# A change to a kernel

A Trainium2 kernel in Tile. Each change is traced through the code before it is run; then its result is given, and at the end why.

## The inputs

From the reference program:

~~~python
D_MODEL = 1024
BATCH = 1
SEQ = 2048
DEPTH = 1
DEC_BATCH = 1
DEC_SEQ = 512
PAST_LEN = 128
HEAD_DIM = 64
A_HEADS = 8
A_WIDTH = A_HEADS * HEAD_DIM
B_HEADS = 4
B_QK_WIDTH = 2 * B_HEADS * HEAD_DIM
B_WIDTH = B_HEADS * 2 * HEAD_DIM
D_MIX = A_WIDTH + B_WIDTH
IN_SPLITS = (A_WIDTH, A_WIDTH, A_WIDTH, A_WIDTH, B_QK_WIDTH, B_QK_WIDTH, B_WIDTH, B_WIDTH)
D_IN_PROJ = A_WIDTH * 4 + B_QK_WIDTH * 2 + B_WIDTH * 2
DILATED_PATTERNS = ((128, 1), (512, 4), (2048, 16))
BAND_BLOCK = 64
DENSE_Q_BLOCK = 128
ROPE_THETA = 500000.0
ROPE_DIM = HEAD_DIM // 4
NORM_EPS = 1e-6
MASK_VALUE = -1e30
kernel_name = "hybrid_dilated_diff_encoder"
_drawn_inputs = setup_inputs
def setup_inputs(seed: int = 0) -> dict:
    key = jax.random.key(seed)
    ks = jax.random.split(key, 16)
    f32 = jnp.float32
    return {
        "x_prompt": jax.random.normal(ks[0], (BATCH, SEQ, D_MODEL), f32),
        "x_sample": jax.random.normal(ks[1], (DEC_BATCH, DEC_SEQ, D_MODEL), f32),
        "c_prompt": jax.random.normal(ks[2], (BATCH, D_MODEL), f32),
        "c_sample": jax.random.normal(ks[3], (DEC_BATCH, D_MODEL), f32),
        "w_in": jax.random.normal(ks[4], (DEPTH, D_MODEL, D_IN_PROJ), f32) * D_MODEL ** -0.5,
        "w_out": jax.random.normal(ks[5], (DEPTH, D_MIX, D_MODEL), f32) * D_MIX ** -0.5,
        "g_pre": 1.0 + 0.02 * jax.random.normal(ks[6], (DEPTH, D_MODEL), f32),
        "g_post": 1.0 + 0.02 * jax.random.normal(ks[7], (DEPTH, D_MODEL), f32),
        "w_ada": jax.random.normal(ks[8], (DEPTH, D_MODEL, 3 * D_MODEL), f32) * (0.5 * D_MODEL ** -0.5),
        "b_ada": 0.01 * jax.random.normal(ks[9], (DEPTH, 3 * D_MODEL), f32),
        "lam_q1": 0.1 * jax.random.normal(ks[10], (DEPTH, HEAD_DIM), f32),
        "lam_k1": 0.1 * jax.random.normal(ks[11], (DEPTH, HEAD_DIM), f32),
        "lam_q2": 0.1 * jax.random.normal(ks[12], (DEPTH, HEAD_DIM), f32),
        "lam_k2": 0.1 * jax.random.normal(ks[13], (DEPTH, HEAD_DIM), f32),
        "g_sub": 1.0 + 0.02 * jax.random.normal(ks[14], (DEPTH, 2 * HEAD_DIM), f32),
    }
def setup_inputs(seed=0):
    import zlib
    import numpy as np
    out = dict(_drawn_inputs(seed))
    spreads = {}
    factors = {'g_pre': 6.734,
     'g_post': 8.0,
     'b_ada': 3.918,
     'lam_q1': 8.0,
     'lam_q2': 3.569,
     'g_sub': 8.0}
    for name, (base, spread) in spreads.items():
        noise = np.random.default_rng([zlib.crc32(name.encode()), seed]).standard_normal(out[name].shape)
        drawn = base * np.exp(spread * noise) if base else spread * noise
        out[name] = __import__('jax').numpy.asarray(drawn.astype(out[name].dtype))
    for name, factor in factors.items():
        out[name] = (out[name] * factor).astype(out[name].dtype)
    return out
~~~

## The kernel

This version passes the check below.

~~~python
import math
from contextlib import ExitStack
import concourse.bass as bass
import concourse.tile as tile
from concourse import mybir
from concourse._compat import with_exitstack
F32 = mybir.dt.float32
F32R = mybir.dt.float32r
F16 = mybir.dt.float16
BF16 = mybir.dt.bfloat16
I32 = mybir.dt.int32
AF = mybir.ActivationFunctionType
ALU = mybir.AluOpType
AX = mybir.AxisListType
PSUM = bass.MemoryType.PSUM
DRAM = bass.MemoryType.DRAM
P = 128
D = 1024
KT = 8
EPS = 1e-6
BIG = 2.0 ** 60
LN2 = math.log(2.0)
OFF = [1, 0, 0]
MCF = [2.5, 2.5]
MCA = [1, 1]
PPB, HLB, WPB, HB = 5, 4, 4, 2
AQ = 1
LEAD = [0, 0, 0, 0]
OPC = [0, 20, 24, 24, 30]
ORDER = (0, 4, 1, 5, 2, 6, 3, 7)
@with_exitstack
def hybrid_kernel(ctx, tc, x_p, x_s, w_in, w_ada, w_out, cvec, cols, lamv, gsub,
                  tab, m23, m1, ident, out_p, out_s):
    nc = tc.nc
    X = {"p": x_p, "s": x_s}
    OUT = {"p": out_p, "s": out_s}
    SQ = {r: X[r].shape[0] for r in "ps"}
    NSB = {r: SQ[r] // 512 for r in "ps"}
    TAB0 = {"p": 0, "s": SQ["p"] // P}
    RI = {"p": 0, "s": 1}
    ROWS = {r: NSB[r] > 1 for r in "ps"}
    SMAX = max(SQ.values())
    NU = len(ORDER)
    NTM = SMAX // P
    const = ctx.enter_context(tc.tile_pool(name="const", bufs=1))
    big = ctx.enter_context(tc.tile_pool(name="big", bufs=1))
    kv = ctx.enter_context(tc.tile_pool(name="kv", bufs=2))
    qp = ctx.enter_context(tc.tile_pool(name="qp", bufs=2))
    ev = ctx.enter_context(tc.tile_pool(name="ev", bufs=2))
    pp = ctx.enter_context(tc.tile_pool(name="pp", bufs=PPB))
    hl = ctx.enter_context(tc.tile_pool(name="hl", bufs=HLB))
    at = ctx.enter_context(tc.tile_pool(name="at", bufs=1))
    tn = ctx.enter_context(tc.tile_pool(name="tn", bufs=6))
    stack_wp = ctx.enter_context(ExitStack())
    wp = stack_wp.enter_context(tc.tile_pool(name="wp", bufs=WPB))
    dr = ctx.enter_context(tc.tile_pool(name="dr", bufs=1, space=DRAM))
    at_buf = at.tile([P, 12288], F16, tag="at", name="at")
    at_n = {3: 0, 2: 0}
    def at_pair(n, *dims):
        i = at_n[n]
        at_n[n] = (i + 1) % n
        w = 12288 // n // 2
        out = []
        for x in range(2):
            t = at_buf[:, (2 * i + x) * w:(2 * i + x) * w + math.prod(dims)]
            names = "abc"[:len(dims)]
            out.append(t.rearrange(f"p ({' '.join(names)}) -> p {' '.join(names)}",
                                   **dict(zip(names[1:], dims[1:]))))
        return out
    PS = {}
    def psum(sw, sc, pj, pv):
        if PS:
            PS["stack"].close()
        st = PS["stack"] = ctx.enter_context(ExitStack())
        PS["w"] = sw
        for tag, n in (("sc", sc), ("pj", pj), ("pv", pv)):
            PS[tag] = st.enter_context(tc.tile_pool(name=f"ps_{tag}{sw}", bufs=n, space=PSUM))
    def PT(shape, tag):
        return T(PS[tag], shape, F32, tag)
    psum(512, 3, 3, 2)
    uid = [0]
    def nm(s):
        uid[0] += 1
        return f"{s}_{uid[0]}"
    RARE = ("p2", "g2", "g3", "G", "E", "S", "mg", "ag")
    def T(pool, shape, dt, tag, **kw):
        if tag in RARE:
            kw = {"bufs": 2}
        return pool.tile(shape, dt, tag=tag, name=nm(tag), **kw)
    def C(shape, dt, name):
        return const.tile(shape, dt, tag=name, name=name)
    mm = nc.tensor.matmul
    act = nc.scalar.activation
    V = nc.vector
    def smul(out, in_, s):
        V.tensor_scalar_mul(out, in_, s)
    id_sb = C([P, P], F32, "id_sb")
    nc.sync.dma_start(id_sb, ident)
    cc = C([P, KT, 2], F32, "cc")
    nc.sync.dma_start(cc, cvec)
    cols_sb = C([P, 42], F32, "cols")
    nc.sync.dma_start(cols_sb, cols)
    tab_sb = C([P, tab.shape[1], 32], F32, "tab_sb")
    nc.sync.dma_start(tab_sb, tab)
    gsub_sb = C([P, 1], F32, "gsub_sb")
    nc.sync.dma_start(gsub_sb, gsub)
    lam_sb = T(hl, [P, 4, 64], F32, "hl")
    nc.sync.dma_start(lam_sb, lamv.partition_broadcast(P))
    EPS_T = EPS
    mhalf = C([P, 1], F32, "mhalf")
    nc.gpsimd.memset(mhalf, -0.5)
    h_dram = {(r, c): dr.tile([P, 2, KT, 512], F16, tag=f"h{r}{c}", name=f"h{r}{c}")
              for r in "ps" for c in range(NSB[r])}
    y_dram = {r: [dr.tile([P, KT, 512], F32, tag=f"y{r}{c}", name=f"y{r}{c}") for c in range(NSB[r])]
              for r in "ps"}
    gg_dram = dr.tile([KT, 2, P], F32, tag="gg", name="gg")
    vb = {r: [dr.tile([4, SQ[r] // 4 + 32, 256], F16, tag=f"vb{r}{i}", name=f"vb{r}{i}") for i in range(2)]
          for r in "ps"}
    lt = T(pp, [P, 64], F32, "pp")
    ld = C([P, 2], F32, "ld")
    for i in range(2):
        V.tensor_tensor_reduce(lt, lam_sb[:, 2 * i, :], lam_sb[:, 2 * i + 1, :], 1.0, 0.0,
                               ALU.mult, ALU.add, ld[:, i:i + 1])
    le = C([P, 2], F32, "le")
    act(le, ld, AF.Exp)
    lam = C([P, 1], F32, "lam")
    V.scalar_tensor_tensor(lam, le[:, 0:1], 0.8 - 0.6, le[:, 1:2], op0=ALU.add, op1=ALU.subtract)
    nlam = C([P, 1], F32, "nlam")
    smul(nlam, lam, -1.0)
    lp1 = C([P, 1], F32, "lp1")
    V.scalar_tensor_tensor(lp1, lam, 0.0, nlam, op0=ALU.add, op1=ALU.max)
    V.tensor_scalar_add(lp1, lp1, 1.0)
    sigc = C([P, 1], F32, "sigc")
    V.reciprocal(sigc, lp1)
    smul(sigc, sigc, 2.0 ** 13)
    def pow2(e_out, inv_out, src, name):
        g = T(tn, [P, 1], F32, "p2")
        V.tensor_scalar_max(g, src, 1e-30)
        V.tensor_scalar(e_out.bitcast(I32), g.bitcast(I32), 0x7F800000, None, op0=ALU.bitwise_and)
        V.tensor_scalar(inv_out.bitcast(I32), e_out.bitcast(I32), 0x7F800000, None, op0=ALU.bitwise_xor)
    one_sb = C([1, P], F32, "one_sb")
    nc.gpsimd.memset(one_sb, 1.0)
    def allmax(col, tag="pv"):
        tp = PT([P, 512], tag)
        nc.tensor.transpose(tp[0:1, 0:P], col, id_sb)
        m = T(tn, [1, 1], F32, "am1")
        V.reduce_max(m, tp[0:1, 0:P], axis=AX.X)
        bc = PT([P, 512], tag)
        mm(bc[:, 0:1], lhsT=one_sb, rhs=m, start=True, stop=True)
        return bc[:, 0:1]
    RAW = {}
    def raw_load(n):
        raw = T(big, [P, KT, 512], F32, "raw", bufs=1)
        nc.sync.dma_start(raw, w_in[ORDER[n]])
        RAW[n] = raw
    th = C([P, KT, 2], F32, "cth")
    act(th, cc, AF.Tanh, scale=0.5)
    smul(cc, cc, 0.5)
    V.scalar_tensor_tensor(cc, th, 1.0, cc, op0=ALU.add, op1=ALU.mult)
    def silu_c():
        scp = T(ev, [P, KT, 32], F32, "tk")
        nc.gpsimd.memset(scp, 0.0)
        nc.gpsimd.tensor_copy(scp[:, :, 0:2], cc)
        return scp
    def ada(ps, wa, scp, b0):
        pr = PT([P, 512], "pj")
        for half in range(2):
            for t in range(4):
                mm(pr[32 * t:32 * t + 32, :], lhsT=scp[:, 4 * half + t, :], rhs=wa[4 * half + t],
                   start=half == 0, stop=half == 1)
        md = T(hl, [P, 512], F32, "hl")
        act(md, pr, AF.Copy)
        for q in range(4):
            mm(ps[:, b0 + q, :], lhsT=md[:, q * P:(q + 1) * P], rhs=cols_sb[:, 40:42], start=True, stop=True)
    mod = C([P, 16, 2], F32, "mod")
    gs, sh, ish = {}, {}, {}
    def modulation():
        ps = PT([P, 16, 2], "pv")
        scp = silu_c()
        was = []
        for n in range(4):
            if n < 2:
                t = T(big, [P, KT, 512], F32, "h", bufs=HB)
                halves = t[:, 0:4], t[:, 4:8]
            elif n == 2:
                halves = [T(kv, [P, KT // 2, 512], F32, "K") for _ in range(2)]
            else:
                halves = [T(wp, [P, KT // 2, 512], F32, "w") for _ in range(2)]
            for h, wh in enumerate(halves):
                nc.sync.dma_start(wh, w_ada[n][:, 4 * h:4 * h + 4])
            was.append([wh[:, k, :] for wh in halves for k in range(4)])
        yield
        for n, wa in enumerate(was):
            ada(ps, wa, scp, 4 * n)
        yield
        V.tensor_tensor(mod, ps, cols_sb[:, 0:16, None].to_broadcast([P, 16, 2]), op=ALU.add)
        for r in "ps":
            i = RI[r]
            gs[r] = C([P, KT], F32, f"gs{r}")
            sh[r] = C([P, KT], F32, f"sh{r}")
            ish[r] = C([P, 1], F32, f"ish{r}")
            V.scalar_tensor_tensor(gs[r], mod[:, 8:16, i], 1.0, cols_sb[:, 24:32], op0=ALU.add, op1=ALU.mult)
            g2 = T(tn, [P, 2], F32, "g2")
            V.tensor_reduce(g2[:, 0:1], gs[r], axis=AX.X, op=ALU.max, apply_absolute_value=True)
            V.tensor_reduce(g2[:, 1:2], mod[:, 0:8, i], axis=AX.X, op=ALU.max, apply_absolute_value=True)
            G = T(tn, [P, 1], F32, "G")
            V.tensor_add(G, g2[:, 0:1], g2[:, 1:2])
            E = T(tn, [P, 1], F32, "E")
            S = T(tn, [P, 1], F32, "S")
            pow2(E, S, allmax(G, "pj"), f"h{r}")
            smul(ish[r], E, 2.0 ** -8)
            smul(S, S, 2.0 ** 7)
            smul(sh[r], mod[:, 0:8, i], S)
            smul(gs[r], gs[r], S)
    gcol = C([P, KT, 2], F32, "gcol")
    def gate_half(n):
        wa = T(big, [P, KT, 512], F32, "raw", bufs=1)
        nc.sync.dma_start(wa, w_ada[4 + n])
        yield 0.0
        ps = PT([P, 4, 2], "pv")
        ada(ps, [wa[:, k, :] for k in range(KT)], silu_c(), 0)
        yield 2.5
        f = slice(4 * n, 4 * n + 4)
        V.tensor_tensor(gcol[:, f], ps, cols_sb[:, 16 + 4 * n:20 + 4 * n, None].to_broadcast([P, 4, 2]), op=ALU.add)
        V.tensor_tensor(gcol[:, f], gcol[:, f], cols_sb[:, 32 + 4 * n:36 + 4 * n, None].to_broadcast([P, 4, 2]),
                        op=ALU.mult)
        yield 0.0
        if n == 1:
            gT = PT([16, P], "pv")
            nc.tensor.transpose(gT, gcol.rearrange("p k r -> p (k r)"), id_sb)
            gs16 = T(ev, [16, P], F32, "o")
            act(gs16, gT, AF.Copy)
            nc.sync.dma_start(gg_dram.rearrange("k r i -> (k r) i"), gs16)
        yield 0.0
    isw = C([P, 8], F32, "isw")
    W = {}
    WS = {}
    def raw_scale(n):
        g, raw = ORDER[n], RAW[n]
        mg = T(tn, [P, 8], F32, "mg")
        for q in range(KT):
            V.tensor_reduce(mg[:, q:q + 1], raw[:, q, :], axis=AX.X, op=ALU.max, apply_absolute_value=True)
            yield 0.0
        ag = T(tn, [P, 1], F32, "ag")
        V.reduce_max(ag, mg, axis=AX.X)
        E = T(tn, [P, 1], F32, "E")
        S = C([P, 1], F32, f"wS{g}")
        pow2(E, S, allmax(ag), f"w{g}")
        smul(isw[:, g:g + 1], E, 2.0 ** -13)
        smul(S, S, 2.0 ** 12)
        WS[n] = S
        yield 0.0
    def raw_split(n, i):
        g, raw, S = ORDER[n], RAW[n], WS[n]
        w = T(wp, [P, KT, 2, 256], F16, "w")
        W[g, ("wqg", "wkv")[i]] = w
        for q in range(4):
            src = raw[:, 2 * q:2 * q + 2, 256 * i:256 * i + 256]
            dst = w[:, 2 * q:2 * q + 2]
            act(dst[:, :, 0, :], src, AF.Copy, scale=S)
            V.scalar_tensor_tensor(dst[:, :, 1, :], src, S, dst[:, :, 0, :], op0=ALU.mult, op1=ALU.subtract)
            yield 0.0
    U = {}
    def unit_scalars(r, g):
        u = {}
        s = T(tn, [P, 8], F32, "us", bufs=3)
        iS = s[:, 0:1]
        V.tensor_mul(iS, ish[r], isw[:, g:g + 1])
        u["nsc"] = s[:, 1:2]
        V.tensor_scalar(s[:, 1:2], iS, iS, -(2.0 ** 35), op0=ALU.mult, op1=ALU.mult)
        V.tensor_scalar_min(s[:, 1:2], s[:, 1:2], -(2.0 ** -60))
        u["sc"] = s[:, 2:3]
        smul(s[:, 2:3], s[:, 1:2], -1.0)
        u["hg"] = s[:, 3:4]
        smul(s[:, 3:4], iS, 0.5)
        if g >= 4:
            kap = s[:, 4:5]
            V.tensor_scalar(kap, lp1, iS, 2.0 ** 5, op0=ALU.mult, op1=ALU.mult)
            u["k2"] = s[:, 5:6]
            V.tensor_scalar(s[:, 5:6], kap, kap, 1.0 / 128, op0=ALU.mult, op1=ALU.mult)
            u["kb"] = s[:, 6:7]
            V.tensor_scalar(s[:, 6:7], kap, s[:, 3:4], 1.0 - (0.8 - 0.6), op0=ALU.mult, op1=ALU.mult)
        else:
            u["ca"] = s[:, 4:5]
            V.tensor_scalar(s[:, 4:5], iS, s[:, 3:4], 2.0 ** 4, op0=ALU.mult, op1=ALU.mult)
            rs = s[:, 5:6]
            V.reciprocal(rs, s[:, 2:3])
            smul(s[:, 1:2], s[:, 1:2], 2.0 * LN2)
            m0, m9 = (0, 992) if r == "p" else (480 - 32 * (SQ[r] // P - 1), 480 + SQ[r] // 4)
            mk = T(qp, [P, m9 - m0 + 768], BF16, "mask" + r, bufs=1)
            for src, dst in ((m23[:, m0:m9], mk[:, 0:m9 - m0]), (m1.rearrange("p a b -> p (a b)"), mk[:, m9 - m0:])):
                t = T(pp, [P, 1024], F32, "pp")[:, 0:src.shape[1]]
                nc.sync.dma_start(t, src)
                V.tensor_scalar(dst, t, rs, 0.5, op0=ALU.mult, op1=ALU.mult)
            u["m23"], u["m0"] = mk[:, 0:m9 - m0], m0
            u["m1"] = mk[:, m9 - m0:].rearrange("p (a b) -> p a b", a=3)
        U[r, g].update(u)
    HT = {}
    def rsqrt_mean(ss, scale):
        v = T(tn, [P, 1], F32, "rv")
        V.tensor_scalar(v, ss, scale, EPS, op0=ALU.mult, op1=ALU.add)
        o = T(tn, [P, 1], F32, "ro")
        nc.gpsimd.tensor_tensor(o, v, mhalf, op=ALU.pow)
        return o
    def spill_h(r, c):
        nc.sync.dma_start(h_dram[r, c], HT[r, c])
    def load_h(r, c):
        hT = T(big, [P, 2, KT, 512], F16, "h", bufs=HB)
        for q in range(4):
            nc.sync.dma_start(hT[:, q // 2, 4 * (q % 2):4 * (q % 2) + 4, :],
                              h_dram[r, c][:, q // 2, 4 * (q % 2):4 * (q % 2) + 4, :])
        HT[r, c] = hT
    def norm_x(r, c):
        xv = X[r].rearrange("(c p j) d -> c p j d", p=P, j=4)
        xs = []
        for j in range(4):
            xt = T(pp, [P, D], F32, "pp")
            nc.sync.dma_start(xt, xv[c, :, j, :])
            ss = T(tn, [P, 1], F32, "ss")
            jk = T(hl, [P, D], BF16, "hl")
            act(jk, xt, AF.Square, accum_out=ss)
            smul(xt, xt, rsqrt_mean(ss, 1.0 / D))
            xs.append(xt)
            yield 0.05
        XN[r, c] = xs
    XN = {}
    def make_h(r, c):
        yield from norm_x(r, c)
        xs = XN[r, c]
        hT = T(big, [P, 2, KT, 512], F16, "h", bufs=HB)
        HT[r, c] = hT
        for k in range(KT):
            tp = PT([P, 4, P], "sc")
            for j in range(4):
                nc.tensor.transpose(tp[:, j, :], xs[j][:, k * P:(k + 1) * P], id_sb)
            yield 0.7
            h32 = T(hl, [P, 512], F32, "hl")
            act(h32, tp, AF.Identity, scale=gs[r][:, k:k + 1], bias=sh[r][:, k:k + 1])
            V.tensor_copy(hT[:, 0, k, :], h32)
            V.tensor_sub(hT[:, 1, k, :], h32, hT[:, 0, k, :])
            yield 0.05
        spill_h(r, c)
    def first_h(r):
        for _ in norm_x(r, 0):
            pass
        xs = XN[r, 0]
        xT = [T(kv, [P, 4, 512], F32, "V") for _ in range(2)]
        for j in range(4):
            for h in range(2):
                tp = PT([P, 4, P], "sc")
                for k in range(4):
                    nc.tensor.transpose(tp[:, k, :], xs[j][:, (4 * h + k) * P:(4 * h + k + 1) * P], id_sb)
                act(xT[h][:, :, j * P:(j + 1) * P], tp, AF.Copy)
        yield
        hT = T(big, [P, 2, KT, 512], F16, "h", bufs=HB)
        HT[r, 0] = hT
        for k in range(KT):
            xk = xT[k // 4][:, k % 4, :]
            act(hT[:, 0, k, :], xk, AF.Identity, scale=gs[r][:, k:k + 1], bias=sh[r][:, k:k + 1])
            V.tensor_scalar(xk, xk, gs[r][:, k:k + 1], sh[r][:, k:k + 1], op0=ALU.mult, op1=ALU.add)
            V.tensor_sub(hT[:, 1, k, :], xk, hT[:, 0, k, :])
        spill_h(r, 0)
        yield
    TERMS = ((0, 0), (0, 1), (1, 0))
    def rope(q32, t0):
        x = q32[:, :, :, 0:16]
        cs = tab_sb[:, t0:t0 + 2, None, 0:16].to_broadcast([P, 2, 2, 16])
        sn = tab_sb[:, t0:t0 + 2, None, 16:24].to_broadcast([P, 2, 2, 8])
        sp = tab_sb[:, t0:t0 + 2, None, 24:32].to_broadcast([P, 2, 2, 8])
        t1 = T(ev, [P, 2, 2, 16], F32, "rp1")
        t2 = T(ev, [P, 2, 2, 16], F32, "rp2")
        nc.gpsimd.tensor_mul(t1, x, cs)
        nc.gpsimd.tensor_mul(t2[:, :, :, 0:8], x[:, :, :, 8:16], sn)
        nc.gpsimd.tensor_mul(t2[:, :, :, 8:16], x[:, :, :, 0:8], sp)
        nc.gpsimd.tensor_add(x, t1, t2)
    def kv_proj(r, g, c):
        w = W[g, "wkv"]
        u = U[r, g]
        hT = HT[r, c]
        isB = g >= 4
        for pr in range(2):
            ps = PT([P, 2, 256], "pj")
            for jj in range(2):
                j = 2 * pr + jj
                for k in range(KT):
                    for i, (a, b) in enumerate(TERMS):
                        mm(ps[:, jj, :], lhsT=hT[:, a, k, j * P:(j + 1) * P], rhs=w[:, k, b, :],
                           start=(k == 0 and i == 0), stop=(k == KT - 1 and i == 2))
                    if k % 2:
                        yield 0.66
            t0 = 4 * c + 2 * pr
            k32 = T(ev, [P, 2, 2, 64], F32, "q32")
            act(k32.rearrange("p a b d -> p a (b d)"), ps[:, :, 0:128], AF.Copy, scale=2.0 ** -19)
            Vt = u["V"][:, t0:t0 + 2, :]
            if isB:
                vh, vl = Vt[:, :, 0:128], Vt[:, :, 128:256]
                pv = ps[:, :, 128:256]
            else:
                v4 = Vt.rearrange("p t (m a b) -> p (t m) a b", m=2, b=64)
                vh, vl = v4[:, :, 0, :], v4[:, :, 1, :]
                pv = ps[:, :, 128:256].rearrange("p t (m b) -> p t m b", b=64)
            act(vh, pv, AF.Copy, scale=2.0 ** -18)
            V.scalar_tensor_tensor(vl, pv, 2.0 ** -18, vh, op0=ALU.mult, op1=ALU.subtract)
            rope(k32, TAB0[r] + t0)
            tk = T(ev, [P, 512], F16, "tk")
            if isB:
                t4 = tk.rearrange("p (t m s d) -> p t m s d", t=2, m=2, s=2)
                x = c % 2 if ROWS[r] else 0
                act(t4[:, :, :, x, :], k32, AF.Copy)
                V.tensor_sub(t4[:, :, :, 1 - x, :], k32, t4[:, :, :, x, :])
                nc.sync.dma_start_transpose(
                    out=u["K"][:, t0:t0 + 2, :, :].rearrange("p t m k -> p (t m) k"), in_=tk)
            else:
                t4 = tk.rearrange("p (m t s d) -> p t m s d", t=2, m=2, s=2)
                act(t4[:, :, :, 0, :], k32, AF.Copy)
                V.tensor_sub(t4[:, :, :, 1, :], k32, t4[:, :, :, 0, :])
                for m in range(2):
                    nc.sync.dma_start_transpose(
                        out=u["K"][:, m, 2 * pr:2 * pr + 2, 16 + P * c:16 + P * (c + 1)],
                        in_=tk[:, 256 * m:256 * m + 256])
                nc.sync.dma_start(
                    u["vb"][2 * pr:2 * pr + 2, 16 + P * c:16 + P * (c + 1), :].rearrange("t p d -> p t d"), Vt)
            yield 0.05
    def new_unit(r, g):
        S = SQ[r]
        Cc = S // 4
        u = U[r, g] = {}
        x = "" if r == "p" else r
        kt = T(kv, [P, 2 * S + 256], F16, "K" + x, bufs=2)
        if g >= 4:
            u["K"] = kt[:, :2 * S].rearrange("p (t m k) -> p t m k", m=2, k=P)
        else:
            u["K"] = kt.rearrange("p (m j i) -> p m j i", m=2, j=4)
            nc.gpsimd.memset(u["K"][:, :, :, 0:16], 0.0)
            nc.gpsimd.memset(u["K"][:, :, :, 16 + Cc:32 + Cc], 0.0)
            u["vb"] = vb[r][g % 2]
        u["V"] = T(kv, [P, S // P, 256], F16, "V" + x, bufs=2)
    def load_v1(r, g, c):
        v1 = T(kv, [P, 5, 256], F16, "V1", bufs=2)
        u = U[r, g]
        for j in range(4):
            nc.sync.dma_start(
                v1[32 * j:32 * j + 32, :, :],
                u["vb"][j, 128 * c:128 * c + 160, :].rearrange("(w u) d -> u w d", u=32))
        u["V1", c] = v1
    def qg_proj(r, g, c):
        w = W[g, "wqg"]
        u = U[r, g]
        hT = HT[r, c]
        Qc = T(qp, [P, 4, 2, 2, P], F16, "Qc", bufs=2)
        for pr in range(2):
            ps = PT([P, 2, 256], "pj")
            for jj in range(2):
                j = 2 * pr + jj
                for k in range(KT):
                    for i, (a, b) in enumerate(TERMS):
                        mm(ps[:, jj, 0:128], lhsT=hT[:, a, k, j * P:(j + 1) * P], rhs=w[:, k, b, 0:128],
                           start=(k == 0 and i == 0), stop=(k == KT - 1 and i == 2))
                    if k % 4 == 3:
                        yield 0.7
            t0 = 4 * c + 2 * pr
            q32 = T(ev, [P, 2, 2, 64], F32, "q32")
            act(q32.rearrange("p a b d -> p a (b d)"), ps[:, :, 0:128], AF.Copy,
                scale=2.0 ** -19 * (1.0 if g >= 4 else 0.5 / LN2))
            rope(q32, TAB0[r] + t0)
            tq = T(ev, [P, 4, 4, 64], F16, "tq")
            qv = q32.rearrange("p t m d -> p (t m) d")
            hs, l0, l1 = (slice(0, 2), 2, 3) if g >= 4 and ROWS[r] else (slice(0, 4, 3), 1, 2)
            act(tq[:, :, hs, :], qv[:, :, None, :].to_broadcast([P, 4, 2, 64]), AF.Copy)
            V.tensor_sub(tq[:, :, l0, :], qv, tq[:, :, 0, :])
            V.tensor_copy(tq[:, :, l1, :], tq[:, :, l0, :])
            nc.sync.dma_start_transpose(
                out=Qc[:, 2 * pr:2 * pr + 2].rearrange("p t m s k -> p (t m s) k"),
                in_=tq.rearrange("p a b d -> p (a b d)"))
            yield 0.05
        ps = PT([P, 512], "pj")
        for k in range(KT):
            for i, (a, b) in enumerate(TERMS):
                mm(ps, lhsT=w[:, k, b, 128:256], rhs=hT[:, a, k, :],
                   start=(k == 0 and i == 0), stop=(k == KT - 1 and i == 2))
            yield 0.65
        th = T(qp, [P, 512], F32, "sg", bufs=3)
        act(th, ps, AF.Tanh, scale=u["hg"])
        V.scalar_tensor_tensor(th, th, 1.0, ps, op0=ALU.add, op1=ALU.mult)
        u["Q", c], u["sg", c] = Qc, th
        yield 0.05
    yam = C([P, sum(NSB.values()), 8], F32, "yam")
    y_made = {}
    def y_out(r, g, c, y):
        V.tensor_reduce(yam[:, c + (r == "s") * NSB["p"], g:g + 1], y, axis=AX.X, op=ALU.max,
                        apply_absolute_value=True)
        nc.sync.dma_start(y_dram[r][c][:, g, :], y)
        y_made[r, c] = y_made.get((r, c), 0) + 1
    class ItemB:
        def __init__(self, r, g, c, j, st):
            self.a = r, g, c, j, st
        def front(self):
            r, g, c, j, st = self.a
            u = U[r, g]
            S = SQ[r]
            HW = min(1024, S)
            NH = S // HW
            K = u["K"]
            Qc = u["Q", c]
            Z = T(tn, [P, 4], F32, "Z")
            pt = {}
            for m in range(2):
                nb = T(tn, [P, 2], F32, "nb")
                pss = []
                for hf in range(NH):
                    ps = PT([P, PS["w"]], "sc")
                    pss.append(ps)
                    for n in range(HW // 512):
                        t = hf * 8 + n * 4
                        mm(ps[:, n * 512:(n + 1) * 512], lhsT=Qc[:, j, m, 0, :], rhs=K[:, t:t + 4, m, :],
                           start=True, stop=False)
                    for n in range(HW // 512):
                        t = hf * 8 + n * 4
                        x = slice(64 * n, 64 * n + 64) if ROWS[r] else slice(0, P)
                        mm(ps[:, n * 512:(n + 1) * 512], lhsT=Qc[x, j, m, 1, :], rhs=K[x, t:t + 4, m, :],
                           start=False, stop=True)
                    V.tensor_scalar(ps[:, :HW], ps[:, :HW], u["nsc"], nb[:, 0:1] if hf else 3e38,
                                    op0=ALU.mult, op1=ALU.min, accum_out=nb[:, hf:hf + 1])
                    yield 0.43 * (HW // 512)
                if m == 0:
                    yield "mid"
                for hf in range(NH):
                    pt[m, hf] = T(pp, [P, 1024], F32, "pp")
                    act(pt[m, hf][:, :HW], pss[hf][:, :HW], AF.Exp, scale=-1.0, bias=nb[:, NH - 1:NH],
                        accum_out=Z[:, 2 * m + hf:2 * m + hf + 1])
            yield "late"
            rz = T(tn, [P, 4], F32, "rz")
            if NH == 2:
                zs = T(tn, [P, 2], F32, "zs")
                V.tensor_add(zs, Z[:, 0::2], Z[:, 1::2])
            else:
                zs = Z[:, 0::2]
            V.reciprocal(rz[:, 0:2], zs)
            V.tensor_scalar(rz[:, 2:3], zs[:, 0:1], rz[:, 1:2], nlam, op0=ALU.mult, op1=ALU.mult)
            nc.gpsimd.tensor_tensor(rz[:, 3:4], rz[:, 0:1], sigc, op=ALU.mult)
            self.ah, self.al = at_pair(3, S // P, P)
            self.lo = []
            for hf in range(NH):
                a = pt[1, hf][:, :HW]
                V.scalar_tensor_tensor(a, a, rz[:, 2:3], pt[0, hf][:, :HW], op0=ALU.mult, op1=ALU.add)
                hi = T(hl, [P, 1024], F16, "hl")
                act(hi[:, :HW], a, AF.Copy, scale=rz[:, 3:4])
                nc.sync.dma_start_transpose(out=self.ah[:, hf * 8:hf * 8 + HW // P, :], in_=hi[:, :HW])
                self.lo.append((a, hi[:, :HW], rz[:, 3:4]))
        def tail1(self):
            HW = min(1024, SQ[self.a[0]])
            for hf, (a, hi, sg) in enumerate(self.lo):
                lo = T(hl, [P, 1024], F16, "hl")
                V.scalar_tensor_tensor(lo[:, :HW], a, sg, hi, op0=ALU.mult, op1=ALU.subtract)
                nc.sync.dma_start_transpose(out=self.al[:, hf * 8:hf * 8 + HW // P, :], in_=lo[:, :HW])
            yield 0.0
        def tail2(self):
            r, g, c, j, st = self.a
            u = U[r, g]
            NT = SQ[r] // P
            Vv = u["V"]
            po = PT([P, 512], "pv")
            for i, (a, b) in enumerate(((self.ah, 0), (self.ah, 1), (self.al, 0))):
                for k in range(NT):
                    mm(po[:, :128], lhsT=a[:, k, :], rhs=Vv[:, k, 128 * b:128 * b + 128],
                       start=(k == 0 and i == 0), stop=(k == NT - 1 and i == 2))
                    if k % 4 == 3:
                        yield 0.23
            self.o = T(ev, [P, P], F32, "o")
            jk = T(ev, [P, P], BF16, "ojk", bufs=1)
            ss = T(tn, [P, 1], F32, "ss")
            act(jk, po[:, :128], AF.Square, accum_out=ss)
            act(self.o, po[:, :128], AF.Copy)
            v = T(tn, [P, 1], F32, "rv")
            nc.gpsimd.tensor_scalar(v, ss, u["k2"], EPS_T, op0=ALU.mult, op1=ALU.add)
            self.rst = T(tn, [P, 1], F32, "ro")
            nc.gpsimd.tensor_tensor(self.rst, v, mhalf, op=ALU.pow)
            nc.gpsimd.tensor_tensor(self.rst, self.rst, u["kb"], op=ALU.mult)
            yield 0.05
        def tail3(self):
            r, g, c, j, st = self.a
            u = U[r, g]
            act(self.o, self.o, AF.Copy, scale=self.rst)
            pt_ = PT([P, 512], "pv")
            nc.tensor.transpose(pt_[:, :128], self.o, id_sb)
            yield 0.1
            if "yt" not in st:
                st["yt"] = T(qp, [P, 4, P], F32, "yt")
            V.scalar_tensor_tensor(st["yt"][:, j, :], pt_[:, :128], gsub_sb, u["sg", c][:, j * P:(j + 1) * P],
                                   op0=ALU.mult, op1=ALU.mult)
            if j == 3:
                y_out(r, g, c, st["yt"].rearrange("p a b -> p (a b)"))
    def krange(r, c):
        k0, k1 = max(0, c - 2), min(SQ[r] // 512, c + 3)
        return k0, k1 - k0
    class ItemA:
        def __init__(self, r, g, c, h, bb, st):
            self.a = r, g, c, h, bb, st
        def front(self):
            r, g, c, h, bb, st = self.a
            u = U[r, g]
            S = SQ[r]
            k0, nk = krange(r, c)
            Cc = P * nk
            NA = Cc + 256
            o = 0 if NA <= 512 else 512 - Cc
            m1 = slice(o + Cc, o + NA)
            NB = S // P
            b = 4 * c + bb
            K = u["K"]
            Qc = u["Q", c]
            ps = PT([P, PS["w"]], "sc")
            for s in range(2):
                for j in range(4):
                    mm(ps[32 * j:32 * j + 32, o:o + Cc], lhsT=Qc[:, j, h, s, 32 * bb:32 * bb + 32],
                       rhs=K[:, h, j, 16 + P * k0:16 + P * k0 + Cc], start=s == 0, stop=s == 1)
            yield 0.53 * Cc / 512
            kw = K[:, h, :, 32 * b:32 * b + 64].rearrange("p j (w u) -> p w j u", w=2)
            for s in range(2):
                for j in range(4):
                    mm(ps[32 * j:32 * j + 32, m1], lhsT=Qc[:, j, h, s, 32 * bb:32 * bb + 32], rhs=kw,
                       start=s == 0, stop=s == 1)
            yield 0.22
            sb = self.sb = T(pp, [P, 1024], F32, "pp")
            nb = T(tn, [P, 2], F32, "nb")
            mo = 480 - 32 * b + P * k0 - u["m0"]
            V.tensor_tensor_reduce(sb[:, :Cc], ps[:, o:o + Cc], u["m23"][:, mo:mo + Cc],
                                   u["nsc"], 3e38, ALU.add, ALU.min, nb[:, 0:1])
            V.tensor_tensor_reduce(sb[:, Cc:NA], ps[:, m1],
                                   u["m1"][:, 0 if b == 0 else 2 if b == NB - 1 else 1, :],
                                   u["nsc"], nb[:, 0:1], ALU.add, ALU.min, nb[:, 1:2])
            yield "mid"
            self.Z = Z = T(tn, [P, 4], F32, "Z")
            act(sb[:, :NA], sb[:, :NA], AF.Exp, scale=-1.0, bias=nb[:, 1:2], accum_out=Z[:, 0:1])
            yield "late"
        def tail1(self):
            r, g, c, h, bb, st = self.a
            Cc = P * krange(r, c)[1]
            NA = Cc + 256
            sb, Z = self.sb, self.Z
            if ("ah", h) not in st:
                st["ah", h], st["al", h] = at_pair(2, 4, Cc // P + 2, P)
            smul(Z[:, 1:2], Z[:, 0:1], 2.0 ** -14)
            rz = Z[:, 2:3]
            V.reciprocal(rz, Z[:, 1:2])
            hi = T(hl, [P, 1024], F16, "hl")
            act(hi[:, :NA], sb[:, :NA], AF.Copy, scale=rz)
            lo = T(hl, [P, 1024], F16, "hl")
            V.scalar_tensor_tensor(lo[:, :NA], sb[:, :NA], rz, hi[:, :NA], op0=ALU.mult, op1=ALU.subtract)
            nc.sync.dma_start_transpose(out=st["ah", h][:, bb], in_=hi[:, :NA])
            nc.sync.dma_start_transpose(out=st["al", h][:, bb], in_=lo[:, :NA])
            yield 0.0
        def tail2(self):
            r, g, c, h, bb, st = self.a
            if bb != 3:
                return
            u = U[r, g]
            k0, NKC = krange(r, c)
            Vv, V1 = u["V"], u["V1", c]
            ah, al = st["ah", h], st["al", h]
            po = PT([P, 512], "pv")
            pj = po.rearrange("p (j b i) -> p j b i", j=4, b=4)
            for j in range(4):
                for kc in range(NKC):
                    for i, a in enumerate((ah, al)):
                        mm(pj[:, j], lhsT=Vv[:, 4 * (k0 + kc) + j, 128 * h:128 * h + 128],
                           rhs=a[:, :, kc, 32 * j:32 * j + 32], start=(j == 0 and kc == 0 and i == 0), stop=False)
                yield 0.11 * NKC
            for bb in range(4):
                for w in range(2):
                    for i, a in enumerate((ah, al)):
                        mm(pj[:, :, bb, :], lhsT=V1[:, bb + w, 128 * h:128 * h + 128],
                           rhs=a[:, bb, NKC + w, :], start=False, stop=(bb == 3 and w == 1 and i == 1))
            yield 0.9
            m = slice(64 * h, 64 * h + 64)
            x = slice(64 - 64 * h, 128 - 64 * h)
            if h == 0:
                st["tsb"] = T(qp, [P, 512], F32, "yt")
            tsb = st["tsb"]
            act(tsb[m, :], po[x, :], AF.Copy, scale=u["ca"][x])
            V.scalar_tensor_tensor(tsb[m, :], po[m, :], u["ca"][m], tsb[m, :], op0=ALU.mult, op1=ALU.add)
        def tail3(self):
            r, g, c, h, bb, st = self.a
            if h == 1 and bb == 3:
                u = U[r, g]
                V.tensor_mul(st["tsb"], st["tsb"], u["sg", c])
                y_out(r, g, c, st["tsb"])
            yield 0.0
    def items(r, g, c):
        st = {}
        if g >= 4:
            return [ItemB(r, g, c, j, st) for j in range(4)]
        return [ItemA(r, g, c, h, bb, st) for h in range(2) for bb in range(4)]
    PIPE = []
    def run_items(its):
        for it in its:
            p1 = PIPE[-1] if PIPE else None
            p2 = PIPE[-2] if len(PIPE) > 1 else None
            front = it.front() if it else iter(("mid", "late"))
            for x in front:
                if x == "mid":
                    if p2:
                        yield from p2.tail2()
                    if isinstance(p2, ItemA):
                        yield from p2.tail3()
                    if p1:
                        yield from p1.tail1()
                elif x == "late":
                    if isinstance(p2, ItemB):
                        yield from p2.tail3()
                else:
                    yield x
            PIPE.append(it)
    WO = {}
    wo = {}
    def wo_scale():
        mg = T(tn, [P, 8], F32, "mg")
        for q in range(4):
            raw = T(wp, [P, 2, D], F32, "w")
            nc.sync.dma_start(raw, w_out[:, 2 * q:2 * q + 2, :])
            for i in range(2):
                V.tensor_reduce(mg[:, 2 * q + i:2 * q + i + 1], raw[:, i, :], axis=AX.X, op=ALU.max,
                                apply_absolute_value=True)
                yield 0.0
        ag = T(tn, [P, 1], F32, "ag")
        V.reduce_max(ag, mg, axis=AX.X)
        E = T(tn, [P, 1], F32, "E")
        wo["S"] = C([P, 1], F32, "woS")
        wo["i"] = C([P, 1], F32, "woi")
        pow2(E, wo["S"], allmax(ag), "wo")
        smul(wo["i"], E, 2.0 ** -13 * 2.0 ** -13)
        smul(wo["S"], wo["S"], 2.0 ** 12)
        yield 0.0
    def load_wo(n):
        if n == 0:
            t = T(big, [P, KT, 2, 512], F16, "raw", bufs=1)
            hi, lo = t[:, :, 0, :], t[:, :, 1, :]
        else:
            hi, lo = [T(kv, [P, KT, 512], F16, tag) for tag in "KV"]
        for q in range(2):
            raw = T(wp, [P, 4, 512], F32, "w")
            nc.sync.dma_start(raw, w_out[:, 4 * q:4 * q + 4, 512 * n:512 * n + 512])
            for k in range(4):
                act(hi[:, 4 * q + k, :], raw[:, k, :], AF.Copy, scale=wo["S"])
                V.scalar_tensor_tensor(lo[:, 4 * q + k, :], raw[:, k, :], wo["S"], hi[:, 4 * q + k, :],
                                       op0=ALU.mult, op1=ALU.subtract)
                yield 0.0
        WO[n] = [(hi[:, k, :], lo[:, k, :]) for k in range(KT)]
    GG = {}
    def load_gg():
        gt = T(wp, [P, 2, D], F32, "w")
        for r in "ps":
            GG[r] = gt[:, RI[r], :]
            nc.sync.dma_start(GG[r].rearrange("p (k i) -> p k i", k=KT),
                              gg_dram[:, RI[r], :].partition_broadcast(P))
    xv = {r: X[r].rearrange("(c p j) d -> c p j d", p=P, j=4) for r in "ps"}
    ov = {r: OUT[r].rearrange("(c p j) d -> c p j d", p=P, j=4) for r in "ps"}
    YS = {}
    def y_scale(r, c):
        ag = T(tn, [P, 1], F32, "ag")
        V.reduce_max(ag, yam[:, c + (r == "s") * NSB["p"], :], axis=AX.X)
        s = T(tn, [P, 4], F32, "ys")
        pow2(s[:, 0:1], s[:, 1:2], allmax(ag), "y")
        V.tensor_scalar(s[:, 0:1], s[:, 0:1], wo["i"], None, op0=ALU.mult)
        smul(s[:, 1:2], s[:, 1:2], 2.0 ** 12)
        V.tensor_scalar(s[:, 2:3], s[:, 0:1], s[:, 0:1], 1.0 / D, op0=ALU.mult, op1=ALU.mult)
        YS[r, c] = s
    def y_first(r, c, j):
        if j == 0:
            y_scale(r, c)
        s = YS[r, c]
        t = T(wp, [P, 8 * D], mybir.dt.uint8, "w")
        y32 = t[:, 0:4 * D].bitcast(F32)
        yh, yl = t[:, 4 * D:6 * D].bitcast(F16), t[:, 6 * D:8 * D].bitcast(F16)
        nc.sync.dma_start(y32.rearrange("p (k i) -> p k i", k=KT), y_dram[r][c][:, :, P * j:P * j + P])
        act(yh, y32, AF.Copy, scale=s[:, 1:2])
        V.scalar_tensor_tensor(yl, y32, s[:, 1:2], yh, op0=ALU.mult, op1=ALU.subtract)
        return yh.rearrange("p (k i) -> p k i", k=KT), yl.rearrange("p (k i) -> p k i", k=KT)
    def out_proj(tiles):
        nxt = None
        for n, (r, c, j) in enumerate(tiles):
            while nxt is None:
                if y_made[r, c] == NU:
                    nxt = y_first(r, c, j)
                else:
                    yield 0.65
            yh, yl = nxt
            nxt = None
            s = YS[r, c]
            if PS["w"] == 512:
                xt, jk = T(pp, [P, D], F32, "pp"), T(pp, [P, D], F32, "pp")
            else:
                t = T(wp, [P, 2, D], F32, "w")
                xt, jk = t[:, 0, :], t[:, 1, :]
            nc.sync.dma_start(xt, xv[r][c, :, j, :])
            ss = T(tn, [P, 2], F32, "ss2")
            for h in range(2):
                ps = PT([P, 512], "pj")
                for k in range(KT):
                    wh, wl = WO[h][k]
                    for i, (a, b) in enumerate(((yh, wh), (yh, wl), (yl, wh))):
                        mm(ps, lhsT=a[:, k, :], rhs=b,
                           start=(k == 0 and i == 0), stop=(k == KT - 1 and i == 2))
                    yield 0.65
                    if nxt is None and n + 1 < len(tiles) and y_made[tiles[n + 1][:2]] == NU:
                        nxt = y_first(*tiles[n + 1])
                sq = T(hl, [P, 512], F32, "hl")
                act(sq, ps, AF.Square, accum_out=ss[:, h:h + 1])
                V.tensor_mul(jk[:, 512 * h:512 * h + 512], ps, GG[r][:, 512 * h:512 * h + 512])
            v = T(tn, [P, 1], F32, "rv")
            V.tensor_add(v, ss[:, 0:1], ss[:, 1:2])
            V.tensor_scalar(v, v, s[:, 2:3], EPS, op0=ALU.mult, op1=ALU.add)
            o = T(tn, [P, 1], F32, "ro")
            nc.gpsimd.tensor_tensor(o, v, mhalf, op=ALU.pow)
            nc.gpsimd.tensor_tensor(o, o, s[:, 0:1], op=ALU.mult)
            V.scalar_tensor_tensor(jk, jk, o, xt, op0=ALU.mult, op1=ALU.add)
            nc.sync.dma_start(ov[r][c, :, j, :], jk)
            yield 0.1
    def run(gen):
        for _ in gen:
            pass
    def chain(*gens):
        for g in gens:
            yield from g
    def call(f, *a):
        f(*a)
        yield 0.0
    def weave(a, b, off=OFF[1]):
        for x in a:
            yield x
            with tc.high_priority(offset=off):
                x = next(b, 0.0)
            yield x
        while True:
            with tc.high_priority(offset=off):
                x = next(b, None)
            if x is None:
                return
            yield x
    def interleave(main, mcost, fill, fcost, lead=0):
        m = f = 0.0
        done = False
        while True:
            with tc.high_priority(offset=OFF[0]):
                cst = next(main, None)
            if cst is None:
                break
            m += cst
            while not done and f / fcost < (m - lead) / mcost:
                try:
                    f += next(fill)
                except StopIteration:
                    done = True
        if not done:
            run(fill)
    assert NSB["s"] == 1
    SBS = [("p", c) for c in range(NSB["p"])] + [("s", 0)]
    NS = len(SBS)
    outp = out_proj([(r, c, j) for r, c in SBS for j in range(4)])
    def upto(gen, cost):
        while cost > 0:
            x = next(gen, None)
            if x is None:
                return
            cost -= x
            yield x
    g0 = ORDER[0]
    h0 = first_h("p")
    next(h0)
    md = modulation()
    next(md)
    raw_load(0)
    run(raw_scale(0))
    run(md)
    for i in (1, 0):
        run(raw_split(0, i))
    next(h0)
    for r in "ps":
        new_unit(r, g0)
        unit_scalars(r, g0)
    zt = T(ev, [16, 4, 256], F16, "tq")
    nc.gpsimd.memset(zt, 0.0)
    for r in "ps":
        for i in range(2):
            Cc = SQ[r] // 4
            nc.sync.dma_start(vb[r][i][:, 0:16, :].rearrange("j p d -> p j d"), zt)
            nc.sync.dma_start(vb[r][i][:, 16 + Cc:32 + Cc, :].rearrange("j p d -> p j d"), zt)
    raw_load(1)
    prev = ("p", 0)
    for n, (r, c) in enumerate(SBS):
        work = [kv_proj(r, g0, c)]
        if n == 0:
            work.append(qg_proj(r, g0, c))
        if n == 2:
            work.append(raw_scale(1))
        if n == 3:
            work += [raw_split(1, 1), raw_split(1, 0)]
        if n + 1 < NS:
            interleave(make_h(*SBS[n + 1]), 6.4, chain(*work), 11 * len(work))
        else:
            run(chain(*work))
    if g0 < 4:
        load_v1("p", g0, 0)
    load_h(*SBS[1])
    psum(1024, 3, 1, 1)
    for n, g in enumerate(ORDER):
        g2 = ORDER[n + 1] if n + 1 < NU else None
        for i, (r, c) in enumerate(SBS):
            fl, fc = [], 0.01
            side = iter(())
            if n + 1 < NU or i + 2 < NS:
                load_h(*SBS[(i + 2) % NS])
            if i == 0 and n + 2 < NU:
                raw_load(n + 2)
            if n + 2 < NU:
                if i == 1:
                    side = raw_scale(n + 2)
                elif i == 2:
                    side = raw_split(n + 2, 1)
                elif i == 4:
                    side = raw_split(n + 2, 0)
            elif n + 2 == NU:
                if i < 2:
                    side = gate_half(i)
                elif i == 2:
                    side = wo_scale()
                elif i == 3:
                    side = load_wo(0)
            elif i == 0:
                side = chain(load_wo(1), call(load_gg))
            if i == 0:
                at_n[3] = 0
            if i == 0 and g2 is not None:
                for x in "ps":
                    new_unit(x, g2)
            r2, c2 = SBS[(i + 1) % NS]
            if i + 1 < NS:
                fl.append(qg_proj(r2, g, c2))
                fc += 11
                if g < 4:
                    fl.append(call(load_v1, r2, g, c2))
            if g2 is not None:
                fl.append(kv_proj(r2, g2, c2))
                fc += 11
                if i + 1 == NS:
                    for x in "ps":
                        fl.insert(0, call(unit_scalars, x, g2))
                    fl.append(qg_proj(r2, g2, c2))
                    fc += 11
                    if g2 < 4:
                        fl.append(call(load_v1, r2, g2, c2))
            if g2 is None and i >= 1:
                fl.append(upto(outp, OPC[i]))
                fc += OPC[i]
            main = run_items(items(r, g, c) + ([None, None] if n + 1 == NU and i + 1 == NS else []))
            if g >= 4:
                mc = MCF[r == "p"] * 4 * (1.55 * SQ[r] / 512 + 0.15)
            else:
                mc = MCA[r == "p"] * 8 * (0.53 * SQ[r] / 2048 + 0.22) + 2 * (0.11 * SQ[r] / 128 + 0.9)
            interleave(main, mc, weave(chain(*fl), side), fc, LEAD[2 * (r == "p") + (g < 4)])
    for x in outp:
        if x == 0.1:
            break
    psum(512, 1, 5, 2)
    run(outp)
_ARGS = ("x_p", "x_s", "w_in", "w_ada", "w_out", "cvec", "cols", "lamv", "gsub",
         "tab", "m23", "m1", "ident")
def _tables(sizes):
    import numpy as np
    half = 8
    f32 = np.float32
    inv = np.power(f32(500000.0), -np.arange(half, dtype=f32) / f32(half)).astype(f32)
    tabs = []
    for S in sizes:
        pos = np.arange(S).astype(f32)
        ang = pos[:, None] * inv[None, :]
        cos, sin = np.cos(ang).astype(f32), np.sin(ang).astype(f32)
        t = np.concatenate([cos, cos, -sin, sin], axis=1)
        tabs.append(t.reshape(S // 512, 128, 4, 32).transpose(1, 0, 2, 3).reshape(128, S // 128, 32))
    tab = np.concatenate(tabs, axis=1)
    p = np.arange(128)
    i = (p % 32)[:, None]
    j = (p // 32)[:, None]
    d = np.arange(992)[None, :] - 480 - i
    cnt = (np.abs(d) <= 64).astype(int) + ((d % 4 == 0) & (np.abs(d) <= 256)).astype(int)
    m23 = np.where(cnt == 2, 1.0, np.where(cnt == 1, 0.0, -BIG)).astype(f32)
    q = np.arange(256)[None, :]
    w, jk, u = q // 128, (q // 32) % 4, q % 32
    rel = 4 * (32 * w - 16 + u - i) + jk - j
    ok = np.abs(rel) <= 64
    first = ok & ~((w == 0) & (u < 16))
    lastm = ok & ~((w == 1) & (u >= 16))
    m1 = np.stack([np.where(m, 0.0, -BIG) for m in (first, ok, lastm)], axis=1).astype(f32)
    return dict(tab=tab, m23=m23, m1=m1, ident=np.eye(128, dtype=f32))
def _layout(inputs):
    import numpy as np
    a = {k: np.asarray(v) for k, v in inputs.items()}
    o = {}
    o["x_p"], o["x_s"] = a["x_prompt"][0], a["x_sample"][0]
    w = a["w_in"][0]
    blocks = []
    for g in range(8):
        base, i = (0, g) if g < 4 else (2048, g - 4)
        q, k, v, gt = (w[:, base + 512 * n + 128 * i: base + 512 * n + 128 * i + 128] for n in range(4))
        blocks.append(np.concatenate([q, gt, k, v], axis=1))
    o["w_in"] = np.stack(blocks).reshape(8, 8, 128, 512).transpose(0, 2, 1, 3)
    o["w_ada"] = a["w_ada"][0].reshape(8, 128, 6, 512).transpose(2, 1, 0, 3)
    o["w_out"] = a["w_out"][0].reshape(8, 128, 1024).transpose(1, 0, 2)
    c = np.stack([a["c_prompt"][0], a["c_sample"][0]], axis=-1)
    o["cvec"] = c.reshape(8, 128, 2).transpose(1, 0, 2)
    o["cols"] = np.concatenate([a["b_ada"][0], a["g_pre"][0], a["g_post"][0]]).reshape(40, 128).T
    sel = np.tile(np.eye(32, 2, dtype=np.float32), (4, 1))
    o["cols"] = np.concatenate([o["cols"], sel], axis=1)
    o["lamv"] = np.concatenate([a["lam_q1"], a["lam_k1"], a["lam_q2"], a["lam_k2"]])
    o["gsub"] = a["g_sub"][0].reshape(128, 1)
    o.update(_tables((o["x_p"].shape[0], o["x_s"].shape[0])))
    return {k: np.ascontiguousarray(o[k]) for k in _ARGS}
def kernel(**inputs):
    import concourse.bacc as _bacc
    import concourse.tile as _tile
    from concourse.bass_utils import run_bass_kernel_spmd as _run
    nc = _bacc.Bacc("TRN2", target_bir_lowering=False, num_devices=1, dynamic_dma_scratch_size=1024)
    arrays, args = {}, []
    lay = _layout(inputs)
    for name in _ARGS:
        arr = lay[name]
        arrays[f"in_{name}_dram"] = arr
        args.append(nc.dram_tensor(f"in_{name}_dram", arr.shape, mybir.dt.from_np(arr.dtype),
                                   kind="ExternalInput").ap())
    for i, name in enumerate(("x_p", "x_s")):
        args.append(nc.dram_tensor(f"out_{i}_dram", lay[name].shape, F32, kind="ExternalOutput").ap())
    with _tile.TileContext(nc, schedule_with_timeline_sim=True) as tc:
        hybrid_kernel(tc, *args)
    r = _run(nc, [arrays], core_ids=[0])
    return (r.results[0]["out_0_dram"][None], r.results[0]["out_1_dram"][None])
~~~

## The check

Each version is built for the chip and then run in the instruction-level simulator with its race detector on. The run must end, and the outputs must be finite and agree with the reference within bounds. A version can fail by a data race, a semaphore race, a deadlock, NaN or inf, wrong values, a read of memory that it has not written, or a refusal by the build. The simulator fills memory that was never written with NaN and refuses most reads of bytes that still belong to an earlier tile. Tile gives a tile its slot at its first write; tiles of one tag take their slots in the order in which the code first writes them, while other ready work may be reordered; a deadlock over slots is found when the kernel is built.

## Change 1, to the kernel above

~~~diff
--- before.py
+++ after.py
@@ -27,7 +27,7 @@
 AQ = 1
 LEAD = [0, 0, 0, 0]
 OPC = [0, 20, 24, 24, 30]
-ORDER = (0, 4, 1, 5, 2, 6, 3, 7)
+ORDER = (4, 0, 5, 1, 6, 2, 7, 3)
 @with_exitstack
 def hybrid_kernel(ctx, tc, x_p, x_s, w_in, w_ada, w_out, cvec, cols, lamv, gsub,
                   tab, m23, m1, ident, out_p, out_s):
@@ -787,11 +787,7 @@
             yh, yl = nxt
             nxt = None
             s = YS[r, c]
-            if PS["w"] == 512:
-                xt, jk = T(pp, [P, D], F32, "pp"), T(pp, [P, D], F32, "pp")
-            else:
-                t = T(wp, [P, 2, D], F32, "w")
-                xt, jk = t[:, 0, :], t[:, 1, :]
+            xt, jk = T(pp, [P, D], F32, "pp"), T(pp, [P, D], F32, "pp")
             nc.sync.dma_start(xt, xv[r][c, :, j, :])
             ss = T(tn, [P, 2], F32, "ss2")
             for h in range(2):
@@ -904,6 +900,8 @@
     load_h(*SBS[1])
     psum(1024, 3, 1, 1)
     for n, g in enumerate(ORDER):
+        if n + 1 == NU and g < 4:
+            psum(1024, 2, 3, 1)
         g2 = ORDER[n + 1] if n + 1 < NU else None
         for i, (r, c) in enumerate(SBS):
             fl, fc = [], 0.01
~~~

### Trace

1. The hunks.
   - Hunk 1 sets `ORDER = (4, 0, 5, 1, 6, 2, 7, 3)`. The first unit becomes a B unit and the last becomes g=3. This touches `g0`, the `raw`, `wS`, `vb` and `U` keys, and which units call `load_v1`.
   - Hunk 2 makes `out_proj` take `xt, jk` always from tag "pp" (5 slots of 4096 bytes), no longer from "w".
   - Hunk 3 calls `psum(1024, 2, 3, 1)` at n=7, since g=3<4.

2. Does PSUM fit in hunk 3? A [P,1024] F32 "sc" tile is 4096 bytes, so two banks. Two of them take 4 banks; pj 3 and pv 1 bring the total to 8. Before it, 3·2+1+1=8. The later `psum(512, 1, 5, 2)` also gives 8. `psum` closes the old stack before opening the new pools, and `PT` looks up `PS[tag]` at call time. Pool names are `ps_sc1024` in both calls, so a name is repeated. The printed code does not show a uniqueness rule, and the Trainium skill does not say.

3. Is a tile of the closed pools still used after n=7 begins? Generators straddling the switch are the PIPE tails. Items of unit 7 (n=6, SBS "s") remain in PIPE: the last two ItemB. Their `tail2` and `tail3` allocate `PT(..., "pv")` at run time from the new pool, and their fronts have finished with `pss`. `interleave` runs `main` and `fill` out, so no half-open projection remains. `gate_half` is a side generator exhausted within its iteration, because `weave` drains `b`. This closes on Tile's tracked release of old tiles.

4. With g0=4, what changes in the prologue? `new_unit(r, 4)` skips the `vb` key and the memsets; `unit_scalars(r, 4)` makes `kap` and needs `lp1`, made earlier. `zt` still fills the margins of all `vb[r][i]`. `kv_proj` takes its isB path and `if g0 < 4: load_v1` is skipped. For n=0, `fl` uses g2=0 in `kv_proj(r2, 0, c2)`, which writes `vb` for chunks 0..3 and s.

5. Who loads V1 for g2=0 at c=0? At i=4, `r2,c2=("p",0)` since (4+1)%5=0. `fl` holds kv_proj(p,0,0), qg_proj, then `load_v1(p,0,0)`. It reads `vb[j, 0:160]`, that is margin 16 plus chunk 0's 128 rows plus 16 rows of chunk 1.

6. When is chunk 1 written? In unit n, iteration i runs `kv_proj(r2,g2,c2)` for SBS[i+1]: i=0 gives p1, i=1 p2, i=2 p3, i=3 s, i=4 p0. Every chunk is written before `load_v1`, so that closes for c=0 and for later c.

7. Are the masks ready? `unit_scalars` sits first in `fl` at i=4, so it precedes `run_items` of the next unit. The mask is one slot per r, written first for g=0 at n=0 and rewritten for g=1 at n=2's end, after g=0's last readers at n=1. In the fill of n=2, unit 5 is main, so the earlier readers are issued. "pp" staging `t` is also released at once.

8. Does the last unit being A deadlock "pp"? At n=7, i>=1, `upto(outp, OPC[i])` interleaves with ItemA. Each ItemA holds one "pp" (`sb`) from front until `tail1`, run at the next item's "mid", after that item's front has allocated its own. So two are live at most. `out_proj` takes two more per tile, which fits 5: sb, sb, xt, jk, spare. The next tile's xt waits on an earlier slot whose readers are already issued. In FIFO order a new `sb` can wait for the older `xt`, freed by that tile's final store. That tile's matmuls may sit behind in program order only if the generator is suspended.

9. Can that suspension close a cycle? Suppose `out_proj` has allocated xt and jk, paused mid-tile. Slots: xt written at once by DMA; jk's first write follows the h=0 matmuls, so it gets its slot later in code order. Meanwhile items allocate sb1..sbN, each freed by its `tail1` one item later. A slot is reused when its own holder releases, with the pair xt/jk holding two and sb two, leaving one. No cycle arises from slot count.

10. Do the "w" slots and other tags suffice? At n=7, `load_wo(1)` takes two "w", `load_gg` one kept for good, `y_first` one each, with the next prefetched: GG+2 = 3 of 4. Removing the [P,2,D] tile lowers demand.11. Correction to step 2: the passing code already reuses `ps_sc512`, `ps_pj512` and `ps_pv512` (first call, then the final call), so repeated names come with a demonstrated precedent.

12. Does `at_buf` aliasing survive B→A first? At the B→A switch the last ItemB's `tail2` is written before the first ItemA's `tail1` (both at the second ItemA's "mid", tail2 first). At A→B, `at_n[3] = 0` makes the first B pair 0:4096, clear of h=1's pair from 6144; the second B pair 4096:8192 is written after h=1's `tail2`.

13. Does the last unit drain? The two `None` items run `tail1` then `tail2` and `tail3` of h=1, bb=3, guarded by `if p1`. `y_made["s",0]` reaches 8.

14. Does `gate_half`, now beside B items at n=6, cycle on the single pv and pj slots? Its `pr`, `md` and `ps` wait only for tiles first written earlier, whose remaining matmuls need no later slot. `po` frees through "o", released by an earlier `tail3`. No loop forms.

15. Weighing: the riskiest access is `xt, jk` on "pp" inside the main loop; two live `sb` plus the pair is 4 of 5, closed by `PPB = 5` and by `tail1` releasing `sb`. The arithmetic per unit is unchanged by its order. The forecast is a pass, with a residual slot deadlock as the main doubt.

Verdict before the run: it passes the check (chance of passing: 82 in 100).

### Result

The version deadlocked.

~~~text
DeadlockException: Deadlock detected!
Tile us_3796_25360 (needed by I-25361, InstTensorTensor from kernel.py::268) is waiting for a slot of tag 'us' of pool 'tn' (bufs=3); all of that tag's slots are held by us_3211_21644, us_3213_21656, us_3792_25344.
Tile pv_3465_23308 (needed by I-23309, InstMatmult from kernel.py::230) is waiting for a slot of tag 'pv' of pool 'ps_pv1024' (bufs=1); all of that tag's slots are held by pv_3464_23291.
Tile hl_3591_24104 (needed by I-24105, InstActivation from kernel.py::547) is waiting for a slot of tag 'hl' of pool 'hl' (bufs=4); all of that tag's slots are held by hl_3560_23926, hl_3561_23930, hl_3578_24049, hl_3579_24052.
Tile pp_3622_24259 (needed by I-24260, InstActivation from kernel.py::529) is waiting for a slot of tag 'pp' of pool 'pp' (bufs=5); all of that tag's slots are held by pp_3586_24087, pp_3587_24089, pp_3616_24237, pp_3617_24239, pp_3621_24257.
Tile sc_3644_24370 (needed by I-24371, InstMatmult from kernel.py::515) is waiting for a slot of tag 'sc' of pool 'ps_sc1024' (bufs=3); all of that tag's slots are held by sc_3620_24248, sc_3631_24282, sc_3632_24288.
Tile h_3788_25333 (needed by I-25334, InstDMACopy from kernel.py::310) is waiting for a slot of tag 'h' of pool 'big' (bufs=2); all of that tag's slots are held by h_3532_23752, h_3664_24549.
Tile Qc_3668_24562 (needed by I-24764, InstDmaTransposeAnt from kernel.py::472) is waiting for a slot of tag 'Qc' of pool 'qp' (bufs=2); all of that tag's slots are held by Qc_3408_22974, Qc_3536_23765.
Tile pj_3778_25203 (needed by I-25204, InstMatmult from kernel.py::387) is waiting for a slot of tag 'pj' of pool 'ps_pj1024' (bufs=1); all of that tag's slots are held by pj_3732_24989.
Tile sg_3777_25200 (needed by I-25201, InstActivation from kernel.py::483) is waiting for a slot of tag 'sg' of pool 'qp' (bufs=3); all of that tag's slots are held by sg_3393_22828, sg_3521_23619, sg_3653_24416.
[cut]
~~~

## Trying a fix

`pv_3465`, needed at line 230, is `gT` of `gate_half(1)`; it waits for `pv_3464`, in the single `pv` slot. That holder is likely `po` of an `ItemB.tail2` suspended between its matmuls. `po` is released only after `act(self.o, ...)`, a later first write of tag "o". But `gs16` is also "o", is written earlier in code, and reads `gT`. So `gT` waits for `po`, `po` for `self.o`, `self.o` for its turn behind `gs16`, and `gs16` for `gT`. The new `ORDER` line puts B unit 7 at n=6; ItemA never uses "o", and step 14 missed this turn. The message is cut. A repair can take `gs16` out of "o". Tag "hl" fits: `po` needs none, and no bytes are added. No other side generator writes "o".

~~~diff
--- before.py
+++ after.py
@@ -229,5 +229,5 @@
             gT = PT([16, P], "pv")
             nc.tensor.transpose(gT, gcol.rearrange("p k r -> p (k r)"), id_sb)
-            gs16 = T(ev, [16, P], F32, "o")
+            gs16 = T(hl, [16, P], F32, "hl")
             act(gs16, gT, AF.Copy)
             nc.sync.dma_start(gg_dram.rearrange("k r i -> (k r) i"), gs16)
~~~

`po` can now finish through "ojk" and "o" without `gs16`, after which `gT` gets the `pv` slot. `gs16` takes 512 bytes in an existing 2048-byte "hl" slot. Two `hi` tiles plus `gs16` leave one of four slots, and nothing that finishes `po` needs "hl". The remaining risk is hidden behind this fault: unit 3 at n=7 shares "pp" with `out_proj` (two `sb` plus `xt`, `jk`, four of five) and uses the new PSUM split. A pass is more likely than not. Chance of passing: 77 in 100.

The patched version passed the check.

The run confirms that taking `gs16` out of tag "o" removes the deadlock, and that nothing else made the check fail. The patch cures the fault and keeps every hunk; in return `gs16` takes turns with `hi` and `lo` in "hl". The try's words that nothing finishing `po` needs "hl" go too far: its matmuls read `self.ah` and `self.al`, which are filled from `hi` and `lo`. Those "hl" tiles are first written before `gs16`, so no loop forms through them. A tag of its own for `gs16` would also separate it, if the space allows. The change's hunks passed together, so none is proven alone, and the patched version was not run on a chip.

## Why change 1 failed

The deciding rule is the check's stated one: tiles of one tag are first written in the order in which the code writes them. A free "o" slot would therefore not have helped. A tile may wait for the "pv" slot of a paused tile only when nothing that finishes the paused tile must itself wait, for a turn or a slot, on the waiting tile or on a tile made from it.

Before the change these lines were protected because the items that ran beside `gate_half(1)` at n=6 were ItemA, which write no "o" tile.

On a chip. The build stops while the instructions are being ordered, so no program exists and nothing reaches a chip.

The trace in hindsight. Step 14 is the false step: "`po` frees through "o", released by an earlier `tail3`. No loop forms." It named the right unit and the right single "pv" slot, but listed only `pr`, `md` and `ps`. It left out `gT` and `gs16`, the "pv" and "o" tiles of the `n == 1` branch, and took a released slot to be enough.

Searching the printed code for tag "o" gives two users, `gs16` and `self.o`. Writing out the yields of `tail2` beside those of `gate_half(1)` shows that `gT` and `gs16` can be emitted between the first matmul into `po` and the copy into `self.o`.

Steps 8 to 10 spent the effort on "pp" and "w" at n=7. The patched version leaves both as the change made them, and it passed. Two of their details are still wrong, without being the fault. Step 10 leaves out `W[3, "wqg"]`, a "w" tile that `qg_proj` reads until i=3, so the demand is 4 of 4 and not 3. In step 8 `xt` is freed by the last `scalar_tensor_tensor`, since the final store reads `jk`.

To carry over. When a reordering makes a side generator run beside a different kind of item, list every tag both use and write out their first writes across the yields. A paused tile in a one-slot pool must not need, in order to be freed, a tile that comes in its own tag after one that waits for that same slot, directly or through a tile that it reads.
